# A change to a kernel

A Trainium2 kernel in raw Bass. Each change is traced through the code before it is run; then its result is given, and at the end why.

## The inputs

From the reference program:

~~~python
D_MODEL = 1024
BATCH = 1
SEQ = 512
DEPTH = 1
DEC_BATCH = 8
DEC_SEQ = 4
PAST_LEN = 512
PAGE_SIZE = 128
ATTN_W = D_MODEL // 2
POOL_W = D_MODEL - ATTN_W
HEAD_DIM = 64
QK_HEAD = 2 * HEAD_DIM
VAL_DIM = 2 * HEAD_DIM
N_HEADS = ATTN_W // VAL_DIM
QK_W = N_HEADS * QK_HEAD
POOL_WINDOWS = (2, 4, 8, 16)
N_POOL_GROUPS = len(POOL_WINDOWS)
POOL_GROUP_W = POOL_W // N_POOL_GROUPS
POOL_BUF = max(POOL_WINDOWS) - 1
IN_W = POOL_W + 2 * QK_W + N_HEADS * VAL_DIM
MIX_W = POOL_W + N_HEADS * VAL_DIM
N_EXPERTS = 32
TOP_K = 4
D_FF = D_MODEL
SWIGLU_LIMIT = 7.0
SWIGLU_ALPHA = 1.702
EXPERT_BLOCK = 128
Q_BLOCK = 128
RMS_EPS = 1e-6
NEG_INF = -1e30
kernel_name = 'hymba_pool_diffattn_moe_step'
_drawn_inputs = setup_inputs
def setup_inputs(seed: int = 0) -> dict:
    key = jax.random.key(seed)
    ks = jax.random.split(key, 26)
    f32 = jnp.float32
    n_pages = PAST_LEN // PAGE_SIZE
    n_used = DEC_BATCH * n_pages
    n_phys = n_used + max(1, n_used // 4)
    def nrm(k, shape, s):
        return jax.random.normal(k, shape, f32) * s
    page_table = jax.random.permutation(ks[5], n_phys)[:n_used].reshape(DEC_BATCH, n_pages).astype(jnp.int32)
    return {
        'x_prompt': nrm(ks[0], (BATCH, SEQ, D_MODEL), 1.0),
        'x_sample': nrm(ks[1], (DEC_BATCH, DEC_SEQ, D_MODEL), 1.0),
        'state_pool': nrm(ks[2], (DEPTH, DEC_BATCH, POOL_BUF, POOL_W), 1.0),
        'cache_k': nrm(ks[3], (DEPTH, n_phys, PAGE_SIZE, N_HEADS, QK_HEAD), 1.0),
        'cache_v': nrm(ks[4], (DEPTH, n_phys, PAGE_SIZE, N_HEADS, VAL_DIM), 1.0),
        'page_table': page_table,
        'norm1_g': 1.0 + nrm(ks[6], (DEPTH, D_MODEL), 0.02),
        'w_in': nrm(ks[7], (DEPTH, D_MODEL, IN_W), D_MODEL ** -0.5),
        'pool_w': nrm(ks[8], (DEPTH, N_POOL_GROUPS, POOL_GROUP_W, POOL_GROUP_W), POOL_GROUP_W ** -0.5),
        'pool_scale': 1.0 + nrm(ks[9], (DEPTH, POOL_W), 0.1),
        'lambda_q1': nrm(ks[10], (DEPTH, HEAD_DIM), 0.1),
        'lambda_k1': nrm(ks[11], (DEPTH, HEAD_DIM), 0.1),
        'lambda_q2': nrm(ks[12], (DEPTH, HEAD_DIM), 0.1),
        'lambda_k2': nrm(ks[13], (DEPTH, HEAD_DIM), 0.1),
        'subln_g': 1.0 + nrm(ks[14], (DEPTH, VAL_DIM), 0.02),
        'w_out': nrm(ks[15], (DEPTH, MIX_W, D_MODEL), MIX_W ** -0.5),
        'norm2_g': 1.0 + nrm(ks[16], (DEPTH, D_MODEL), 0.02),
        'router_w': nrm(ks[17], (DEPTH, D_MODEL, N_EXPERTS), D_MODEL ** -0.5),
        'router_b': nrm(ks[18], (DEPTH, N_EXPERTS), 0.01),
        'w1': nrm(ks[19], (DEPTH, N_EXPERTS, D_MODEL, 2 * D_FF), D_MODEL ** -0.5),
        'b1': nrm(ks[20], (DEPTH, N_EXPERTS, 2 * D_FF), 0.01),
        'w2': nrm(ks[21], (DEPTH, N_EXPERTS, D_FF, D_MODEL), D_FF ** -0.5),
        'b2': nrm(ks[22], (DEPTH, N_EXPERTS, D_MODEL), 0.01),
        'normf_g': 1.0 + nrm(ks[23], (D_MODEL,), 0.02),
    }
def setup_inputs(seed=0):
    import zlib
    import numpy as np
    out = dict(_drawn_inputs(seed))
    spreads = {}
    factors = {'lambda_q1': 3.948, 'b1': 8.0, 'b2': 8.0, 'normf_g': 2.903}
    for name, (base, spread) in spreads.items():
        noise = np.random.default_rng([zlib.crc32(name.encode()), seed]).standard_normal(out[name].shape)
        drawn = base * np.exp(spread * noise) if base else spread * noise
        out[name] = jnp.asarray(drawn.astype(out[name].dtype))
    for name, factor in factors.items():
        out[name] = (out[name] * factor).astype(out[name].dtype)
    return out
~~~

## The kernel

This version passes the check below. Parts that the changes do not touch are left out, as marked.

~~~python
from contextlib import ExitStack
import numpy as np
import concourse.bass as bass
from concourse import mybir
ALU = mybir.AluOpType
ACT = mybir.ActivationFunctionType
F32 = mybir.dt.float32
F32R = mybir.dt.float32r
I32 = mybir.dt.int32
U32 = mybir.dt.uint32
AX = mybir.AxisListType.X
P = 128
D = 1024
# ... lines 14 to 18 left out
NT = len(TILES)
# ... lines 20 to 25 left out
NE = 32
TOPK = 4
KT = D // P
EPS = 1e-6
LAMBDA_INIT = 0.2
LIMIT = 7.0
ALPHA = 1.702
# ... lines 33 to 39 stand in the diff
PRO = 12
TABLE = NE + 3
SPARE = NE + 2
# ... lines 43 to 47 left out
A_H, A_XG, A_OH = 0, 5120, 6144
A_ACT, A_G, A_SIG, A_L, A_Y, A_TMP = 7168, 8192, 9216, 10240, 11264, 12288
# ... lines 50 to 104 left out
UNITS = units()
LAST_UNIT = [max(i for i, u in enumerate(UNITS) if u[0] == c) + 1 for c in range(8)]
def build(nc, a):
# ... lines 108 to 113 left out
    with ExitStack() as ctx:
# ... lines 115 to 118 left out
        raw = sb("raw", [P, RAW, CH])
# ... lines 120 to 128 left out
        st = sb("stats", [P, 64])
# ... lines 130 to 146 left out
        def A(at, *shape):
            n = int(np.prod(shape))
            v = ar[:, at:at + n]
# ... lines 150 to 157 left out
        rbias, lgt, sel, oh4, kv4 = A(A_RT, NE), A(A_RT + 32, NE), A(A_RT + 64, NT, NE), A(A_RT + 224, 4, NE), A(A_RT + 352, 4, NE)
        tri, ones = A(A_TRI, P), A(A_TRI + P, P)
        iota = cst[:, C_IOTA:C_IOTA + 640]
# ... lines 161 to 175 stand in the diff
        q_blk, s_smp, p_t, o_ts = A(A_QB, 32, 32), A(A_S, 2, 544), A(A_PT, 2, 5, 64), A(A_OTS, 128)
        h_res, xg, onehot = A(A_H, NT, D), A(A_XG, D), A(A_OH, NT, P)
        act, glu, sig, lin, y_sb, tmp = (A(v, D) for v in (A_ACT, A_G, A_SIG, A_L, A_Y, A_TMP))
        g2, h2_t, h2, rw = A(A_G2, D), A(A_H2T, 2, D), A(A_H2, 2, D), A(A_RW, KT, NE)
        junk = A(A_ACT, D)
# ... lines 181 to 187 left out
        s_raw = [sem(f"raw_loaded{i}") for i in range(RAW)]
        s_hi, s_lo = sem("hi_done"), sem("lo_done")
        s_pad, s_ss, s_rt, s_xn, s_tp = sem("pads_zeroed"), sem("squares_summed"), sem("root_done"), sem("xn_done"), sem("xn_transposed")
        s_th, s_tl = sem("xt_hi_done"), sem("xt_lo_done")
        s_dve, s_act_c, s_pool_c = sem("dve_chain"), sem("act_chain"), sem("pool_chain")
        s_bh, s_lam, s_lame = sem("bias_rounded"), sem("lambda_dots"), sem("lambda_exps")
        s_z, s_ze = sem("z_unit_done"), sem("z_unit_out")
# ... lines 195 to 203 left out
        s_xr, s_w, s_he = sem("x_reloaded"), sem("w_out_unit"), sem("h_unit")
# ... lines 205 to 211 left out
        s_g, s_s, s_l, s_t, s_ac = sem("glu_clamped"), sem("sigmoid_done"), sem("lin_clamped"), sem("gated"), sem("act_done")
# ... lines 213 to 215 left out
        s_gf, s_fs, s_fr, s_fo = sem("gf_loaded"), sem("final_squares"), sem("final_root"), sem("final_done")
# ... lines 217 to 220 left out
        def first(m):
            return PRO + W1C + PER * (m - 1)
        def second(m):
            return PRO + W1C + PER * m + W1C
        EXTRA = PRO + PER * NE
        assert EXTRA % RAW == 0 and EXTRA % RING == 0 and PRO % RAW == 0
        def slot_count(g, off):
            return g * 2, off
        class Chunks:
            def __init__(self, base, step):
                self.base, self.step = base, step
            def raw_slot(self, j):
                return (self.base + j) % RAW
            def slot(self, j):
                return (self.base + j) % RING
# ... lines 236 to 242 stand in the diff
            with eng.If(most > P):
                ran = eng.alloc_register("blocks_ran")
                eng.reg_mov(ran, 0)
                with eng.Fori(0, NE) as e:
                    many = eng.value_load(cnt[0:1, bass.ds(e, 1)], min_val=0, max_val=NTOK)
                    with eng.Fori(0, 4) as r:
                        with eng.If(many > r * P + P):
                            body(e, r, eng.snap(ran, min_val=0, max_val=NTOK * TOPK // P))
# ... lines 251 to 253 left out
        def _(sp):
            def load_x(t):
                src, r = x_in[t]
                n = TILES[t][1]
                if t >= 2:
# ... lines 259 to 276 stand in the diff
                sp.dma_start(ar[rows, 2 * D:3 * D], a["b2"][0]).then_inc(s_cst, 16)
            for i, n in enumerate(("lambda_q1", "lambda_k1", "lambda_q2", "lambda_k2")):
                sp.dma_start(lamv[:, i * HD:(i + 1) * HD], a[n].to_broadcast([P, HD])).then_inc(s_cst, 16)
            sp.dma_start(gsub, a["subln_g"].to_broadcast([P, P])).then_inc(s_cst, 16)
            with nc.allow_non_contiguous_dma("512 words"):
                sp.dma_start(psc[:], a["pool_scale"][0].rearrange("(g p) -> p g", p=P)).then_inc(s_cst, 16)
# ... lines 283 to 294 stand in the diff
            sp.wait_ge(s_cst, 16 * 13)
            def load_pages(cache, b, parity, signal):
                for n in range(PAGES):
                    pg = sp.value_load(pt[0:1, bass.ds(b * PAGES + n, 1)], min_val=0, max_val=a[cache].shape[1] - 1)
                    sp.dma_start(page[:, PAGES * parity + n, :],
# ... lines 300 to 306 stand in the diff
                    load_pages("cache_k", bb * 2 + b, b, s_pg[b])
            for b in range(2):
# ... lines 309 to 315 left out
            for t in range(NT):
                src, r = x_in[t]
                n = TILES[t][1]
                sp.dma_start(h_res[0:n, t, :], src[r:r + n, :]).then_inc(s_xr, 16)
            sp.dma_start(g2, a["norm2_g"].to_broadcast([P, D])).then_inc(s_late2, 16)
            sp.dma_start(rbias, a["router_b"].to_broadcast([P, NE])).then_inc(s_late2, 16)
            sp.dma_start(ar[:, A_TRI:A_TRI + 2 * P], a["c_tri"]).then_inc(s_late2, 16)
            sp.dma_start(rw, a["router_w"][0].rearrange("(k p) e -> p k e", p=P)).then_inc(s_late2, 16)
            def load_expert(ck, j, e, k, second_half):
                if second_half:
                    src = a["w2"][0][bass.ds(e, 1), 256 * k:256 * k + 256, :].rearrange("a (k p) n -> p (a k) n", p=P)
                    dst = raw[:, ck.raw_slot(j), :].rearrange("p (k n) -> p k n", k=2)
                else:
                    src = a["w1"][0][bass.ds(e, 1), P * k:P * k + P, :].rearrange("a p n -> (a p) n")
                    dst = raw[:, ck.raw_slot(j), :]
# ... lines 331 to 338 stand in the diff
                for j in range(PER):
                    sp.wait_ge(s_lo, ck.number(j) - RAW + 1)
                    if j < W1C:
                        load_expert(ck, j, n + 1, j, False)
                    else:
                        load_expert(ck, j, n, j - W1C, True)
# ... lines 345 to 347 left out
            tail = Chunks(PRO + W1C + PER * (NE - 1), 0)
            for j in range(W2C):
                sp.wait_ge(s_lo, tail.number(j) - RAW + 1)
                load_expert(tail, j, NE - 1, j, True)
            sp.wait_ge(s_tab, 3)
            def further(e, r, i):
                ck = Chunks(EXTRA, i)
                for j in range(PER):
                    sp.wait_ge(s_lo, ck.number(j) - RAW + 1)
                    load_expert(ck, j, e, j % W1C, j >= W1C)
                sp.wait_ge(s_sca, i * 16 + 16 * (NE + 1))
                sp.sem_inc(s_carry, 1)
            further_blocks(sp, further)
# ... lines 361 to 367 stand in the diff
                    sp.wait_ge(s_fo, t - 1)
                sp.dma_start(ar[0:n, 5120 + 4096 * (t % 2):5120 + 4096 * (t % 2) + 4096], y_rows[r:r + n, :]).then_inc(s_fy[t % 2], 16)
            y_out = [(a["y_prompt"].rearrange("b t d -> (b t) d"), 128 * t) for t in range(4)] + [(a["y_sample"].rearrange("b t d -> (b t) d"), 0)]
            for t, (r, n) in enumerate(TILES):
                sp.wait_ge(s_fo, t + 1)
                dst, o = y_out[t]
                sp.dma_start(dst[o:o + n, :], raw[0:n, t // 2, D * (t % 2):D * (t % 2) + D]).then_inc(s_out, 16)
# ... lines 375 to 377 left out
        def _(pool):
# ... lines 379 to 383 left out
            pool.wait_ge(s_ze, LAST_UNIT[1])
            pool.dma_start(a["new_pool_prompt"][0, 0], u_nat[P - BUF:P, 3, :]).then_inc(s_ust, 16)
# ... lines 386 to 390 left out
            pool.wait_ge(s_ze, LAST_UNIT[5])
            store(k_nat, "new_k_prompt", "new_k_sample")
            pool.wait_ge(s_ze, LAST_UNIT[7])
# ... lines 394 to 409 left out
            def alone():
                pool.sem_inc(s_carry, 1)
            def make_onehot(m, column, rows, chain):
                if not isinstance(m, int) or m > 0:
                    pool.wait_ge(s_ix, m)
                alone()
# ... lines 416 to 418 left out
                alone()
# ... lines 420 to 422 left out
            def gather(m, column, chain, before):
                pool.wait_ge(s_ixe, m + 1)
                if not isinstance(m, int) or m > 0:
                    pool.wait_ge(s_xt, before)
                    pool.wait_ge(s_gat, m * 16)
                alone()
                pool.tensor_copy(idx_g[:], idx[:, bass.ds(column, 1), 0]).then_inc(s_pool_c, 1)
                pool.wait_ge(s_pool_c, chain + 3)
                alone()
                pool.indirect_dma_start(out=xg, out_offset=None, in_=h2_dram,
                                        in_offset=bass.IndirectOffsetOnAxis(ap=idx_g[:, 0:1], axis=0),
                                        bounds_check=NTOK - 1, oob_is_err=False).then_inc(s_gat, 16)
            def gated(m, half):
                cols = slice(512 * half, 512 * half + 512)
                pool.wait_ge(s_s, m * 2 + (half + 1))
                pool.tensor_tensor(tmp[:, cols], glu[:, cols], sig[:, cols], ALU.mult).then_inc(s_t, 1)
                pool.wait_ge(s_t, m * 2 + (half + 1))
# ... lines 440 to 446 stand in the diff
                alone()
                pool.tensor_copy(idx_s[:], idx[:, bass.ds(column, 1), 1]).then_inc(s_pool_c, 1)
                pool.wait_ge(s_pool_c, chain + 1)
                pool.wait_ge(s_ye, m + 1)
                alone()
# ... lines 452 to 472 left out
            def further(e, r, i):
                chain = i * 5 + (4 * NE + 8)
                pool.wait_ge(s_ix, i + (NE + 2))
                alone()
                pool.tensor_copy(slots, iota[:, bass.ds(r * P + P, P)]).then_inc(s_pool_c, 1)
                make_onehot(i + (NE + 2), e, slots, chain)
                gather(i + (NE + 2), SPARE, chain, i + (NE + 1))
                for half in range(2):
                    gated(i + NE, half)
                scatter(i + NE, SPARE, chain + 3)
# ... lines 483 to 486 left out
        def _(act_e):
            def gate_exp(t):
# ... lines 489 to 504 stand in the diff
                    act_e.wait_ge(s_tp, t)
                act_e.activation(xn[0:n, :], x_buf[0:n, t % 2, :], ACT.Square, accum_out=st[0:n, 2 + t:3 + t]).then_inc(s_ss, 1)
                act_e.wait_ge(s_dve, 2 * t + 1)
                act_e.activation(st[0:n, 8 + t:9 + t], st[0:n, 8 + t:9 + t], ACT.Sqrt).then_inc(s_rt, 1)
                act_e.wait_ge(s_tp, t + 1)
                if t == 0:
# ... lines 511 to 517 stand in the diff
            act_e.wait_ge(s_lam, 1)
            act_e.activation(st[:, 16:18], st[:, 14:16], ACT.Exp).then_inc(s_lame, 1)
            act_e.wait_ge(s_bh, 2)
            for i, (c, kind, t, part) in enumerate(UNITS):
                act_e.wait_ge(s_z, i + 1)
# ... lines 523 to 527 left out
                else:
                    n = TILES[t][1]
                    col = 256 * (c % 2)
                    dst = {"u": u_nat, "k": k_nat, "v": v_nat}[kind]
# ... lines 532 to 540 stand in the diff
                    act_e.wait_ge(s_po, g - 1)
                act_e.activation(d_t[g % 2][:, 0:512], ps[:, 2 * (g % 2), :], ACT.Copy)
                act_e.activation(d_t[g % 2][:, 512:544], ps[:, 2 * (g % 2) + 1, 0:32], ACT.Copy).then_inc(s_de, 1)
# ... lines 544 to 557 left out
            def o_hi(i, n):
                act_e.wait_ge(s_ot, i + 1)
                src = ps[:, 7, :].rearrange("p (h c) -> p h c", c=P)[:, :, 0:n]
                act_e.activation(t_hi[:, 4:8, P * i:P * i + n], src, ACT.Copy).then_inc(s_oh_, 1)
# ... lines 562 to 567 left out
            for i in range(17):
                if i < 16:
                    nk = P * (i // 4 + 1)
                    act_e.wait_ge(s_mx, i + 1)
                    for c in range(2):
                        w = pr[:, 2 * (i % 2) + c, 0:nk]
                        e = act_e.activation(w, w, ACT.Exp, bias=st[:, 20 + 2 * (i % 2) + c:21 + 2 * (i % 2) + c],
                                             accum_out=st[:, 24 + 2 * (i % 2) + c:25 + 2 * (i % 2) + c])
# ... lines 576 to 584 left out
            for m in range(NB * H):
# ... lines 586 to 588 left out
                act_e.activation(kt_s[:, m % 3, :], ps[:, m % 3, :], ACT.Copy).then_inc(s_kc, 1)
            for t in range(2):
                act_e.wait_ge(s_smx, t + 1)
                act_e.activation(s_smp[:, t, :], s_smp[:, t, :], ACT.Exp, bias=st[:, 32 + t:33 + t], accum_out=st[:, 34 + t:35 + t]).then_inc(s_se, 1)
            act_e.wait_ge(s_vb, NB)
# ... lines 594 to 600 stand in the diff
                act_e.activation(junk[0:n, :], h_res[0:n, t, :], ACT.Square, accum_out=st[0:n, 36 + t:37 + t]).then_inc(s_n2, 1)
                act_e.wait_ge(s_n2, t + 1)
# ... lines 603 to 605 left out
            for t, (_, n) in enumerate(TILES):
# ... lines 607 to 609 left out
                src = ps[:, 4 + 2 * (t % 2):6 + 2 * (t % 2), :].rearrange("p b (k c) -> p (b k) c", c=P)[:, :, 0:n]
                act_e.activation(h2_t[:, t % 2, :].rearrange("p (k c) -> p k c", c=P)[:, :, 0:n], src, ACT.Copy).then_inc(s_h2e, 1)
                if t >= 1:
                    gate_exp(t - 1)
# ... lines 614 to 620 stand in the diff
                act_e.activation(dst, src, ACT.Copy).then_inc(done, 1)
            def selector(dst, e):
                return act_e.activation(dst[:], cst[0:2 * NE, bass.ds(C_EYE + e, 1)].to_broadcast([2 * NE, P]), ACT.Copy)
            def sigmoid(m, half):
                cols = slice(512 * half, 512 * half + 512)
                act_e.wait_ge(s_g, m * 2 + (half + 1))
                if not isinstance(m, int) or m > 0:
                    act_e.wait_ge(s_ac, m * 2)
                act_e.activation(sig[:, cols], glu[:, cols], ACT.Sigmoid, scale=ALPHA).then_inc(s_s, 1)
            def y_out(m, done):
                act_e.wait_ge(s_pc, done)
# ... lines 632 to 652 stand in the diff
                for j in range(j0, 4):
                    expert_hi(ck, j)
                    if j == 2 and not (isinstance(n, int) and n == 0):
                        y_out(n - 1, ck.number(0) - PRO)
# ... lines 657 to 671 stand in the diff
            for j in range(3):
                expert_hi(tail, j)
            y_out(NE - 2, tail.number(0) - PRO)
            rows_hi(NE - 1, s_at, s_ah, act_hi)
            selector(sel_w2, NE - 1).then_inc(s_bs, 1)
            expert_hi(tail, 3)
            y_out(NE - 1, PER * NE)
            act_e.wait_ge(s_tab, 3)
            def further(e, r, i):
# ... lines 681 to 684 left out
                for j in range(W1C):
                    expert_hi(ck, j)
# ... lines 687 to 689 left out
                for j in range(W1C, PER):
                    expert_hi(ck, j)
                y_out(i + NE, ck.number(PER) - PRO)
                act_e.wait_ge(s_sca, i * 16 + 16 * (NE + 1))
                act_e.sem_inc(s_carry, 1)
# ... lines 695 to 701 stand in the diff
        def _(v):
            chain = [0]
            def link(ins):
                chain[0] += 1
                ins.then_inc(s_dve, 1)
                v.wait_ge(s_dve, chain[0])
            def split_lo(slot_raw, slot, hi_done):
# ... lines 709 to 715 stand in the diff
                link(v.tensor_scalar(st[0:n, 8 + t:9 + t], st[0:n, 2 + t:3 + t], 1.0 / D, EPS, ALU.mult, ALU.add))
                v.wait_ge(s_rt, t + 1)
                link(v.reciprocal(st[0:n, 2 + t:3 + t], st[0:n, 8 + t:9 + t]))
                v.scalar_tensor_tensor(out=xn[0:n, :], in0=x_buf[0:n, t % 2, :], scalar=st[0:n, 2 + t:3 + t], in1=g1[0:n, :],
                                       op0=ALU.mult, op1=ALU.mult).then_inc(s_xn, 1)
# ... lines 721 to 727 stand in the diff
            v.scalar_tensor_tensor(out=bias_r[:], in0=bias_r[:].bitcast(F32), scalar=cst[0:2 * NE, C_NEGM:C_NEGM + 1],
                                   in1=ar[0:2 * NE, 0:3 * D], op0=ALU.mult, op1=ALU.add).then_inc(s_bh, 1)
            lv = lamv.rearrange("p (a b n) -> p a b n", a=2, b=2)
            link(v.tensor_tensor(lv[:, :, 0, :], lv[:, :, 0, :], lv[:, :, 1, :], ALU.mult))
            v.tensor_reduce(st[:, 14:16], lv[:, :, 0, :], AX, ALU.add).then_inc(s_lam, 1)
# ... lines 733 to 735 left out
            link(v.tensor_scalar(st[:, 18:19], cst[:, C_M1:C_M1 + 1], neglam, cst[:, C_M0:C_M0 + 1], ALU.mult, ALU.add))
            link(v.tensor_scalar(gsub, gsub, 1.0 - LAMBDA_INIT, None, ALU.mult))
            def k_out(hp):
                v.wait_ge(s_kt, hp + 1)
                for hh in range(2):
# ... lines 741 to 752 stand in the diff
                v.scalar_tensor_tensor(out=t_lo[:, g, 0:512], in0=ps[:, b, :], scalar=psc[:, g:g + 1],
                                       in1=t_hi[:, g, 0:512].bitcast(F32), op0=ALU.mult, op1=ALU.subtract)
                v.scalar_tensor_tensor(out=t_lo[:, g, 512:544], in0=ps[:, b + 1, 0:32], scalar=psc[:, g:g + 1],
                                       in1=t_hi[:, g, 512:544].bitcast(F32), op0=ALU.mult, op1=ALU.subtract).then_inc(s_pl, 1)
            def o_norm(i, n):
                src = ps[0:n, 6, :].rearrange("p (h c) -> p h c", c=P)
# ... lines 759 to 762 left out
                link(v.tensor_tensor(o_sq[0:n], o_nat[0:n], o_nat[0:n], ALU.mult))
                link(v.tensor_reduce(st[0:n, 28:32], o_sq[0:n].rearrange("p (h c) -> p h c", c=P), AX, ALU.add))
                v.tensor_scalar(st[0:n, 28:32], st[0:n, 28:32], 1.0 / P, EPS, ALU.mult, ALU.add).then_inc(s_os, 1)
                v.wait_ge(s_or, i + 1)
                link(v.reciprocal(st[0:n, 28:32], st[0:n, 28:32]))
                link(v.tensor_tensor(ov, src, st[0:n, 28:32].unsqueeze(2).to_broadcast([n, 4, P]), ALU.mult))
                v.tensor_tensor(ov, ov, gsub[0:n].unsqueeze(1).to_broadcast([n, 4, P]), ALU.mult).then_inc(s_on, 1)
            def o_lo(i, n):
                v.wait_ge(s_oh_, i + 1)
                src = ps[:, 7, :].rearrange("p (h c) -> p h c", c=P)[:, :, 0:n]
                v.tensor_tensor(t_lo[:, 4:8, P * i:P * i + n], src, t_hi[:, 4:8, P * i:P * i + n].bitcast(F32), ALU.subtract).then_inc(s_ol, 1)
            def bias_max(i):
# ... lines 775 to 784 left out
                v.tensor_scalar(st[:, 20 + p2:22 + p2], st[:, 20 + p2:22 + p2], -1.0, None, ALU.mult).then_inc(s_mx, 1)
            def weights(i):
# ... lines 787 to 794 left out
                v.scalar_tensor_tensor(out=aa[:, i % 2, 0:nk], in0=pr[:, p2 + 1, 0:nk], scalar=st[:, 25 + p2:26 + p2],
                                       in1=aa[:, i % 2, 0:nk], op0=ALU.mult, op1=ALU.add).then_inc(s_a, 1)
# ... lines 797 to 819 left out
            for t in range(2):
# ... lines 821 to 823 left out
                link(v.scalar_tensor_tensor(out=s_smp[:, t, 512:544], in0=dist_s[:, 512 + 32 * t:544 + 32 * t], scalar=cst[:, C_SLOPE:C_SLOPE + 1],
                                            in1=ps[:, 3 + 3 * t, 0:32], op0=ALU.mult, op1=ALU.add))
                link(v.tensor_reduce(st[:, 32 + t:33 + t], s_smp[:, t, :], AX, ALU.max))
                v.tensor_scalar(st[:, 32 + t:33 + t], st[:, 32 + t:33 + t], -1.0, None, ALU.mult).then_inc(s_smx, 1)
                v.wait_ge(s_se, t + 1)
                link(v.reciprocal(st[:, 34 + t:35 + t], st[:, 34 + t:35 + t]))
                link(v.tensor_tensor(st[:, 34 + t:35 + t], st[:, 34 + t:35 + t], st[:, 18:19], ALU.mult))
                v.tensor_scalar(s_smp[:, t, :], s_smp[:, t, :], st[:, 34 + t:35 + t], None, ALU.mult).then_inc(s_sa, 1)
                v.wait_ge(s_ptr, t + 1)
                w = ps[:, 0 + t, :].rearrange("p (k x c q) -> p k x c q", k=4, c=2, q=NS)
                for k in range(4):
                    link(v.tensor_copy(p_t[:, t, k, :].rearrange("p (x q) -> p x q", q=NS), w[:, k, :, 0, :]))
                    v.tensor_tensor(p_t[:, t, k, :].rearrange("p (x q) -> p x q", q=NS), p_t[:, t, k, :].rearrange("p (x q) -> p x q", q=NS), w[:, k, :, 1, :], ALU.add)
# ... lines 837 to 839 left out
                v.tensor_tensor(pn, pn, w[:, :, 1, :], ALU.add).then_inc(s_pe, 1)
            v.wait_ge(s_o6, 1)
            o_norm(4, 32)
            o_lo(4, 32)
            v.wait_ge(s_xr, 16 * NT)
# ... lines 845 to 852 stand in the diff
            start = Chunks(PRO, 0)
            v.wait_ge(s_late2, 64)
            link(v.memset(sel, 0.0))
            for t, (_, n) in enumerate(TILES):
                v.wait_ge(s_n2, t + 1)
                v.tensor_scalar(st[0:n, 36 + t:37 + t], st[0:n, 36 + t:37 + t], 1.0 / D, EPS, ALU.mult, ALU.add).then_inc(s_r2, 1)
            def norm2(t):
# ... lines 860 to 865 left out
                v.scalar_tensor_tensor(out=h2[0:n, t % 2, :], in0=h_res[0:n, t, :], scalar=st[0:n, 36 + t:37 + t], in1=g2[0:n, :],
                                       op0=ALU.mult, op1=ALU.mult).then_inc(s_h2, 1)
            def choose(t):
# ... lines 869 to 872 left out
                v.tensor_tensor(lgt[0:n], ps[0:n, t % 2, 0:NE], rbias[0:n], ALU.add).then_inc(s_lge, 1)
                v.wait_ge(s_lge, t + 1)
                link(v.max(top[0:n], lgt[0:n]))
                v.tensor_scalar(st[0:n, 44:45], top[0:n, 0:1], -1.0, None, ALU.mult).then_inc(s_gm, 1)
# ... lines 877 to 888 left out
                v.tensor_scalar(gate[0:n, t, :], gate[0:n, t, :], st[0:n, 46:47], None, ALU.mult).then_inc(s_sel, 1)
# ... lines 890 to 903 left out
            def expert_lo(ck, j):
                split_lo(ck.raw_slot(j), ck.slot(j), ck.number(j + 1))
            def indices(m, column, link_at):
                v.wait_ge(s_ix, m + 1)
                v.tensor_scalar(unused[:], ps[:, 6, 0:2], 0.0, UNUSED, ALU.is_equal, ALU.mult).then_inc(s_dve, 1)
                v.wait_ge(s_dve, link_at + 1)
                v.scalar_tensor_tensor(out=idx[:, bass.ds(column, 1), :].rearrange("p a b -> p (a b)"), in0=ps[:, 6, 0:2], scalar=-1.0, in1=unused[:],
                                       op0=ALU.add, op1=ALU.add).then_inc(s_ixe, 1)
            def rows_lo(m, hi_sem, done, dst, dst_hi):
                v.wait_ge(hi_sem, m + 1)
                src = ps[:, 6:8, :].rearrange("p b (k c) -> p (b k) c", c=P)
                v.tensor_tensor(dst, src, dst_hi.bitcast(F32), ALU.subtract).then_inc(done, 1)
            def clamp(m, half, w1_done):
                cols = slice(512 * half, 512 * half + 512)
                src = ps[:, 2 * half:2 * half + 2, :].rearrange("p b (n two) -> p two (b n)", two=2)
                v.wait_ge(s_pc, w1_done)
# ... lines 920 to 966 stand in the diff
            for j in range(3):
# ... lines 968 to 984 stand in the diff
                v.wait_ge(s_sca, i * 16 + 16 * (NE + 1))
                v.sem_inc(s_carry, 1)
            further_blocks(v, further)
            v.wait_ge(s_gf, 16)
            v.wait_ge(s_ol, NT)
            cf = s_fc
            for t, (_, n) in enumerate(TILES):
                v.wait_ge(s_fy[t % 2], 16 * (t // 2 + 1))
                rows = ar[:, 5120 + 4096 * (t % 2):5120 + 4096 * (t % 2) + 4096].rearrange("p (k d) -> p k d", k=TOPK)
                for k in range(TOPK):
                    e = v.scalar_tensor_tensor(out=h_res[0:n, t, :], in0=rows[0:n, k, :], scalar=gate[0:n, t, k:k + 1],
                                               in1=h_res[0:n, t, :], op0=ALU.mult, op1=ALU.add)
# ... lines 997 to 1000 left out
                v.wait_ge(s_fr, 2 * t + 1)
                v.tensor_scalar(st[0:n, 50 + t:51 + t], st[0:n, 50 + t:51 + t], 1.0 / D, EPS, ALU.mult, ALU.add).then_inc(s_fs, 1)
                v.wait_ge(s_fr, 2 * t + 2)
# ... lines 1004 to 1010 stand in the diff
            for t, (_, n) in enumerate(TILES):
                pe.wait_ge(s_xn, t + 1)
                if t >= 2:
                    pe.wait_ge(s_tl, t - 1)
                for k in range(KT):
                    last = pe.transpose(ps[:, 2 * (t % 2) + k // 4, P * (k % 4):P * (k % 4) + n], xn[0:n, P * k:P * k + P], ident[0:n, 0:n])
# ... lines 1017 to 1022 left out
            def k_transposes(hp):
                pe.wait_ge(s_ze, LAST_UNIT[4 + hp])
                if hp:
                    pe.wait_ge(s_kte, 1)
                for hh in range(2):
                    cols = slice(P * (2 * hp + hh), P * (2 * hp + hh) + P)
                    for t in range(4):
                        pe.transpose(ps[:, 2 * hh, P * t:P * t + P], k_nat[:, t, cols], ident)
                    last = pe.transpose(ps[:, 2 * hh + 1, 0:32], k_nat[0:32, 4, cols], ident[0:32, 0:32])
                last.then_inc(s_kt, 1)
            wv = [[r[:, s, :].rearrange("p (k n) -> p k n", k=KT) for s in range(RING)] for r in (hi, lo)]
            for i, (c, kind, t, part) in enumerate(UNITS):
                pe.wait_ge(s_lo, c + 1)
# ... lines 1036 to 1042 stand in the diff
                        last = three(ps[:, bank, 0:n], [y[:, k, P * t:P * t + P] for y in w],
                                     [y[:, k, 512 * part:512 * part + n] for y in (t_hi, t_lo)], k == 0, k == KT - 1)
                    else:
                        last = three(ps[:, bank, 0:256], [y[:, k, P * t:P * t + P] for y in (t_hi, t_lo)],
                                     [y[:, k, :] for y in w], k == 0, k == KT - 1)
                last.then_inc(s_z, 1)
                if i + 1 == LAST_UNIT[5]:
                    k_transposes(0)
                if i + 1 == LAST_UNIT[6]:
                    k_transposes(1)
            def diff(g):
# ... lines 1054 to 1056 left out
                ch = slice(P * g, P * g + P)
                for j in range(4):
                    out = ps[:, b, P * j:P * j + P]
                    if j:
                        pe.matmul(out, u_nat[:, j - 1, ch], band[:, g, 2, :], start=True, stop=False)
                    pe.matmul(out, u_nat[:, j, ch], band[:, g, 1 if j else 0, :], start=not j, stop=True)
                pe.matmul(ps[:, b + 1, 0:32], state[0:NB * BUF, ch], sband[0:NB * BUF, g, 0, :], start=True, stop=False)
                pe.matmul(ps[:, b + 1, 0:32], u_smp[0:32, ch], sband[0:32, g, 1, :], start=False, stop=True).then_inc(s_d, 1)
            def linear(g):
# ... lines 1066 to 1070 left out
                pe.matmul(ps[:, b + 1, 0:32], pw[:, g, :], d_t[g % 2][:, 512:544], start=True, stop=True).then_inc(s_po, 1)
# ... lines 1072 to 1143 left out
            for b in range(NB):
# ... lines 1145 to 1147 left out
                for h in range(H):
                    x = NS * (H * (b % 4) + h)
                    out = ps[:, 7, 32 * h + NS * b:32 * h + NS * b + NS]
                    for k in range(PAGES):
                        pe.matmul(out, page[:, PAGES * (b % 2) + k, P * h:P * h + P], p_t[:, t, k, x:x + NS], start=k == 0, stop=False)
# ... lines 1153 to 1159 left out
            pe.wait_ge(s_ol, NT)
            for i in range(20):
                c, t = i // 5, i % 5
# ... lines 1163 to 1169 stand in the diff
                last.then_inc(s_w, 1)
            pe.wait_ge(s_late2, 64)
            pe.wait_ge(s_he, 20)
            def router(t):
# ... lines 1174 to 1178 left out
                for k in range(KT):
                    last = pe.matmul(ps[0:n, t % 2, 0:NE], hv[:, k, 0:n], rw[:, k, :], start=k == 0, stop=k == KT - 1)
                last.then_inc(s_lg, 1)
            for t, (_, n) in enumerate(TILES):
# ... lines 1183 to 1185 left out
                for k in range(KT):
# ... lines 1187 to 1205 left out
            def row_transposes(src, wait, value, done):
# ... lines 1207 to 1216 left out
            def expert_chunk(ck, j, lhs, k, banks, first_k, bias):
                pe.wait_ge(s_lo, ck.number(j + 1))
                tiles = 4 // banks
                base_bank = 0 if banks == 4 else 4
                for kk in range(tiles):
                    row = tiles * k + kk
                    for q, (l, r) in enumerate(((0, hi), (0, lo), (1, hi))):
                        for b in range(banks):
                            at = 512 * (banks * kk + b)
# ... lines 1226 to 1232 left out
            def w1(ck, j, m, selected, rows_ready):
                if j == 0:
                    pe.wait_ge(s_xl, rows_ready)
                    if not isinstance(m, int) or m > 0:
                        pe.wait_ge(s_l, m * 2)
# ... lines 1238 to 1260 left out
            def body(n):
                ck = Chunks(PRO + W1C, n)
                for j in range(W1C):
                    if j == 2:
                        act_transposes(n)
                    if j == 4:
                        pe.wait_ge(s_al, n + 1)
                        index_product(n + 3)
                    if j == 6:
                        pe.wait_ge(s_ixe, n + 4)
                        x_transposes(n + 2, n + 3)
                    w1(ck, j, n + 1, n + 2, n + 2)
                for j in range(W1C, PER):
                    w2(ck, j, n, n + 2)
# ... lines 1275 to 1318 left out
~~~

## The check

Each version is built for the chip and then run in the instruction-level simulator with its race detector on. The run must end, and the outputs must be finite and agree with the reference within bounds. A version can fail by a data race, a semaphore race, a deadlock, NaN or inf, wrong values, a read of memory that it has not written, or a refusal by the build. The simulator fills memory that was never written with NaN and refuses most reads of bytes that still belong to an earlier tile.

## Change 1, to the kernel above

~~~diff
--- before.py
+++ after.py
@@ -33,7 +33,7 @@
 WINDOWS = (2, 4, 8, 16)
 SLOPES = [2.0 ** (-8.0 * (h + 1) / H) for h in range(H)]
 MASKED = 1e34
-RAW, RING = 6, 3
+RAW, RING = 4, 4
 CH = 2048
 W1C, W2C = 8, 4
 PER = W1C + W2C
@@ -161,15 +161,15 @@
         v_nat, q_t, k_t = A(A_V, NT, 512), A(A_QT, H, NTOK), A(A_KT, H, NTOK)
         dist, dist_s = A(A_DIST, 512), A(A_DIST + 512, 576)
         k_nat, u_smp = A(A_KN, NT, 512), A(A_US, 512)
-        u_nat = raw[:, 5, :].rearrange("p (t n) -> p t n", t=4)
+        u_nat = raw[:, 3, :].rearrange("p (t n) -> p t n", t=4)
         band = A(A_BAND, 4, 3, P)
         sband = A(A_BAND + 1536, 4, 2, 32)
-        x_buf = raw[:, 3, :].rearrange("p (a n) -> p a n", a=2)
-        xn, g1 = raw[:, 4, 0:D], raw[:, 4, D:2 * D]
-        state, pw = raw[:, 3, 0:512], raw[:, 3, 512:1024].rearrange("p (g n) -> p g n", g=4)
-        d_t = [raw[:, 3, 1024:1568], raw[:, 4, 0:544]]
-        page = raw[:, 3:5, :].rearrange("p s (a n) -> p (s a) n", a=4)
-        kt_s = raw[:, 5, 0:1536].rearrange("p (a n) -> p a n", a=3)
+        x_buf = raw[:, 1, :].rearrange("p (a n) -> p a n", a=2)
+        xn, g1 = raw[:, 2, 0:D], raw[:, 2, D:2 * D]
+        state, pw = raw[:, 1, 0:512], raw[:, 1, 512:1024].rearrange("p (g n) -> p g n", g=4)
+        d_t = [raw[:, 1, 1024:1568], raw[:, 2, 0:544]]
+        page = raw[:, 1:3, :].rearrange("p s (a n) -> p (s a) n", a=4)
+        kt_s = raw[:, 3, 0:1536].rearrange("p (a n) -> p a n", a=3)
         pr = A(A_P, 4, 512)
         aa, at_sb = A(A_A, 2, 512), A(A_AT, 2, 512)
         o_nat, o_sq = A(A_ON, 512), A(A_SQ, 512)
@@ -236,7 +236,7 @@
             def number(self, j):
                 return self.step * PER + (self.base + j)
             def loaded(self, j):
-                before = 4 if self.raw_slot(j) < 3 else 0
+                before = PRO if self.raw_slot(j) == 0 else 0
                 return self.step * (16 * PER // RAW) + 16 * (before + (self.base + j - PRO) // RAW + 1)
         def further_blocks(eng, body):
             most = eng.value_load(cnt[0:1, NE:NE + 1], min_val=0, max_val=NTOK)
@@ -259,18 +259,16 @@
                     sp.wait_ge(s_xn, t - 1)
                 sp.dma_start(x_buf[0:n, t % 2, :], src[r:r + n, :]).then_inc(s_x[t % 2], 16)
             def load_pro(g):
-                if g >= 3:
-                    sp.wait_ge(s_lo, g - 2)
+                if g:
+                    sp.wait_ge(s_lo, g)
                 src = w_in[:, :, 256 * g:256 * g + 256] if g < 8 else w_out[:, :, 256 * (g - 8):256 * (g - 8) + 256]
-                sp.dma_start(raw[:, g % 3, :].rearrange("p (k n) -> p k n", k=KT), src).then_inc(s_raw[g % 3], 16)
+                sp.dma_start(raw[:, 0, :].rearrange("p (k n) -> p k n", k=KT), src).then_inc(s_raw[0], 16)
             load_x(0)
             sp.dma_start(g1, a["norm1_g"].to_broadcast([P, D])).then_inc(s_g1, 16)
             load_x(1)
             sp.dma_start(cst[:], a["c_misc"]).then_inc(s_g1, 16)
             load_pro(0)
             load_x(2)
-            load_pro(1)
-            load_pro(2)
             for half in range(2):
                 rows = slice(NE * half, NE * half + NE)
                 sp.dma_start(ar[rows, 0:2 * D], a["b1"][0]).then_inc(s_cst, 16)
@@ -283,12 +281,14 @@
             sp.dma_start(pt[:], a["page_table"].rearrange("b n -> (b n)").rearrange("(a n) -> a n", a=1)).then_inc(s_cst, 16)
             sp.dma_start(ar[:, A_DIST:A_DIST + 1088], a["c_dist"]).then_inc(s_cst, 16)
             sp.dma_start(ar[:, A_BAND:A_BAND + 1792], a["c_band"]).then_inc(s_cst, 16)
-            for t in (3, 4):
-                load_x(t)
+            load_pro(1)
+            load_x(3)
+            load_pro(2)
+            load_x(4)
             sp.wait_ge(s_xn, NT)
             sp.dma_start(state[0:NB * BUF, :], a["state_pool"][0].rearrange("b t n -> (b t) n")).then_inc(s_late, 16)
             sp.dma_start(pw, a["pool_w"][0].rearrange("g c e -> c g e")).then_inc(s_late, 16)
-            for g in range(3, 11):
+            for g in range(3, PRO):
                 load_pro(g)
             sp.wait_ge(s_po, 4)
             sp.wait_ge(s_ust, 32)
@@ -300,7 +300,6 @@
                                  a[cache][0][bass.ds(pg, 1)].rearrange("a t h d -> (a t) (h d)")).then_inc(signal, 16)
             for b in range(2):
                 load_pages("cache_k", b, b, s_pg[b])
-            load_pro(11)
             with sp.Fori(1, NB // 2) as bb:
                 for b in range(2):
                     sp.wait_ge(s_kp, bb * 8 + (H * (b + 1) - 8))
@@ -331,8 +330,8 @@
                 return sp.dma_start(dst, src).then_inc(s_raw[ck.raw_slot(j)], 16)
             start = Chunks(PRO, 0)
             for j in range(W1C):
-                if start.raw_slot(j) < 3 or j >= RAW:
-                    sp.wait_ge(s_lo, PRO + j - (3 if j < 3 else RAW) + 1)
+                if j >= RAW:
+                    sp.wait_ge(s_lo, PRO + j - RAW + 1)
                 load_expert(start, j, 0, j, False)
             def body_loads(n):
                 ck = Chunks(PRO + W1C, n)
@@ -361,7 +360,7 @@
             sp.wait_ge(s_pc, PER * NE)
             sp.wait_ge(s_gat, 16 * (NE + 2))
             sp.wait_ge(s_sca, 16 * NE)
-            sp.dma_start(raw[:, 5, 0:D], a["normf_g"].rearrange("(a n) -> a n", a=1).to_broadcast([P, D])).then_inc(s_gf, 16)
+            sp.dma_start(raw[:, 3, 0:D], a["normf_g"].rearrange("(a n) -> a n", a=1).to_broadcast([P, D])).then_inc(s_gf, 16)
             y_rows = y_dram.rearrange("(t k) d -> t (k d)", k=TOPK)
             for t, (r, n) in enumerate(TILES):
                 if t >= 2:
@@ -440,7 +439,8 @@
                 pool.wait_ge(s_l, m * 2 + (half + 1))
                 if not isinstance(m, int) or m > 0:
                     pool.wait_ge(s_at, m)
-                pool.tensor_tensor(act[:, cols], tmp[:, cols], lin[:, cols], ALU.mult).then_inc(s_ac, 1)
+                pool.scalar_tensor_tensor(out=act[:, cols], in0=lin[:, cols], scalar=1.0, in1=tmp[:, cols],
+                                          op0=ALU.add, op1=ALU.mult).then_inc(s_ac, 1)
             def scatter(m, column, chain):
                 if not isinstance(m, int) or m > 0:
                     pool.wait_ge(s_sca, m * 16)
@@ -489,16 +489,13 @@
                 n = TILES[t][1]
                 act_e.wait_ge(s_gm, t + 1)
                 act_e.activation(gate[0:n, t, :], top[0:n, 0:4], ACT.Exp, bias=st[0:n, 44:45], accum_out=st[0:n, 45:46]).then_inc(s_ge, 1)
-            def split_hi(slot_raw, slot, loaded, number):
+            def split_hi(slot_raw, slot, loaded):
                 act_e.wait_ge(s_raw[slot_raw], loaded)
                 act_e.activation(hi[:, slot, :], raw[:, slot_raw, :], ACT.Copy).then_inc(s_hi, 1)
             def pro_hi(g):
-                if g >= 3:
-                    if g <= 10:
-                        act_e.wait_ge(s_z, LAST_UNIT[g - 3])
-                    else:
-                        act_e.wait_ge(s_w, 5 * (g - 10))
-                split_hi(g % 3, g % 3, 16 * (g // 3 + 1), g)
+                if g >= RING:
+                    act_e.wait_ge(s_z, LAST_UNIT[g - RING])
+                split_hi(0, g % RING, 16 * (g + 1))
             for t, (_, n) in enumerate(TILES):
                 act_e.wait_ge(s_x[t % 2], 16 * (t // 2 + 1))
                 if t >= 1:
@@ -511,7 +508,7 @@
                     act_e.wait_ge(s_pad, 1)
                 src = ps[:, 2 * (t % 2):2 * (t % 2) + 2, :].rearrange("p b (k c) -> p (b k) c", c=P)[:, :, 0:n]
                 act_e.activation(t_hi[:, :, P * t:P * t + n], src, ACT.Copy).then_inc(s_th, 1)
-                if t < 3:
+                if t < RING:
                     pro_hi(t)
             act_e.wait_ge(s_cst, 16 * 13)
             act_e.activation(bias_r[:], ar[0:2 * NE, 0:3 * D], ACT.Copy).then_inc(s_bh, 1)
@@ -532,9 +529,7 @@
                     dst = u_smp[0:n, col:col + 256] if kind == "u" and t == 4 else dst[0:n, t, col:col + 256]
                     act_e.activation(dst, ps[0:n, bank, 0:256], ACT.Copy).then_inc(s_ze, 1)
                 if i + 1 in LAST_UNIT:
-                    g = LAST_UNIT.index(i + 1) + 3
-                    if g < 11:
-                        pro_hi(g)
+                    pro_hi(LAST_UNIT.index(i + 1) + RING)
             def pool_diff(g):
                 act_e.wait_ge(s_d, g + 1)
                 if g >= 2:
@@ -594,7 +589,6 @@
             act_e.activation(o_ts, ps[:, 7, 0:P], ACT.Copy).then_inc(s_oe, 1)
             o_root(4, 32)
             o_hi(4, 32)
-            pro_hi(11)
             start = Chunks(PRO, 0)
             for t, (_, n) in enumerate(TILES):
                 act_e.wait_ge(s_he, 15 + t + 1)
@@ -614,7 +608,7 @@
             gate_exp(4)
             def expert_hi(ck, j):
                 act_e.wait_ge(s_pc, ck.number(j) - PRO - RING + 1)
-                split_hi(ck.raw_slot(j), ck.slot(j), ck.loaded(j), None)
+                split_hi(ck.raw_slot(j), ck.slot(j), ck.loaded(j))
             def rows_hi(m, src_sem, done, dst):
                 act_e.wait_ge(src_sem, m + 1)
                 src = ps[:, 6:8, :].rearrange("p b (k c) -> p (b k) c", c=P)
@@ -632,21 +626,19 @@
                 if not isinstance(m, int) or m > 0:
                     act_e.wait_ge(s_sca, m * 16)
                 act_e.activation(y_sb, ps[:, 4:6, :].rearrange("p b n -> p (b n)"), ACT.Copy).then_inc(s_ye, 1)
-            for j in range(3):
-                if j == 0:
-                    act_e.wait_ge(s_w, 20)
-                split_hi(start.raw_slot(j), start.slot(j), start.loaded(j), None)
+            act_e.wait_ge(s_w, 20)
+            for j in range(RING):
+                split_hi(start.raw_slot(j), start.slot(j), start.loaded(j))
             rows_hi(0, s_xt, s_xh, x_hi)
             selector(sel_w1, 0).then_inc(s_bs, 1)
-            for j in range(3, W1C):
+            for j in range(RING, W1C):
                 expert_hi(start, j)
             head = Chunks(PRO + W1C, 0)
-            expert_hi(head, 0)
-            expert_hi(head, 1)
+            for j in range(4):
+                expert_hi(head, j)
             act_e.wait_ge(s_pc, W1C)
             rows_hi(1, s_xt, s_xh, x_hi)
             sigmoid(0, 0)
-            expert_hi(head, 2)
             sigmoid(0, 1)
             def body(n, j0=0):
                 ck = Chunks(PRO + W1C, n)
@@ -657,15 +649,13 @@
                 rows_hi(n, s_at, s_ah, act_hi)
                 selector(sel_w1, n + 1)
                 selector(sel_w2, n).then_inc(s_bs, 1)
-                for j in range(4, 10):
+                for j in range(4, PER):
                     expert_hi(ck, j)
                 act_e.wait_ge(s_pc, ck.number(W1C) - PRO)
                 rows_hi(n + 2, s_xt, s_xh, x_hi)
                 sigmoid(n + 1, 0)
-                expert_hi(ck, 10)
                 sigmoid(n + 1, 1)
-                expert_hi(ck, 11)
-            body(0, 3)
+            body(0, 4)
             with act_e.Fori(1, NE - 1) as n:
                 body(n)
             tail = Chunks(PRO + W1C + PER * (NE - 1), 0)
@@ -695,7 +685,7 @@
             further_blocks(act_e, further)
             for t, (_, n) in enumerate(TILES):
                 act_e.wait_ge(s_fs, 2 * t + 1)
-                act_e.activation(raw[0:n, 3 + t % 2, 0:D], h_res[0:n, t, :], ACT.Square, accum_out=st[0:n, 50 + t:51 + t]).then_inc(s_fr, 1)
+                act_e.activation(raw[0:n, 3, D:2 * D], h_res[0:n, t, :], ACT.Square, accum_out=st[0:n, 50 + t:51 + t]).then_inc(s_fr, 1)
                 act_e.wait_ge(s_fs, 2 * t + 2)
                 act_e.activation(st[0:n, 50 + t:51 + t], st[0:n, 50 + t:51 + t], ACT.Sqrt).then_inc(s_fr, 1)
         @block.vector
@@ -709,7 +699,7 @@
                 v.wait_ge(s_hi, hi_done)
                 v.tensor_tensor(lo[:, slot, :], raw[:, slot_raw, :], hi[:, slot, :].bitcast(F32), ALU.subtract).then_inc(s_lo, 1)
             def pro_lo(g):
-                split_lo(g % 3, g % 3, g + 1)
+                split_lo(0, g % RING, g + 1)
             v.wait_ge(s_g1, 32)
             for t, (_, n) in enumerate(TILES):
                 v.wait_ge(s_ss, t + 1)
@@ -721,7 +711,7 @@
                 v.wait_ge(s_th, t + 1)
                 src = ps[:, 2 * (t % 2):2 * (t % 2) + 2, :].rearrange("p b (k c) -> p (b k) c", c=P)[:, :, 0:n]
                 v.tensor_tensor(t_lo[:, :, P * t:P * t + n], src, t_hi[:, :, P * t:P * t + n].bitcast(F32), ALU.subtract).then_inc(s_tl, 1)
-                if t < 3:
+                if t < RING:
                     pro_lo(t)
             v.wait_ge(s_cst, 16 * 13)
             v.wait_ge(s_bh, 1)
@@ -741,12 +731,12 @@
                     v.tensor_copy(k_t[:, 2 * hp + hh, 0:512], ps[:, 2 * hh, :])
                     last = v.tensor_copy(k_t[:, 2 * hp + hh, 512:544], ps[:, 2 * hh + 1, 0:32])
                 last.then_inc(s_kte, 1)
-            for g in range(3, 9):
+            for g in range(RING, 10):
                 pro_lo(g)
             k_out(0)
-            pro_lo(9)
+            pro_lo(10)
             k_out(1)
-            pro_lo(10)
+            pro_lo(11)
             for g in range(4):
                 v.wait_ge(s_ph, g + 1)
                 b = 4 + 2 * (g % 2)
@@ -845,8 +835,6 @@
             for i in range(20):
                 c, t = i // 5, i % 5
                 n = TILES[t][1]
-                if i == 5:
-                    pro_lo(11)
                 v.wait_ge(s_w, i + 1)
                 dst = h_res[0:n, t, 256 * c:256 * c + 256]
                 v.tensor_tensor(dst, ps[0:n, i % 4, 0:256], dst, ALU.add).then_inc(s_he, 1)
@@ -920,47 +908,37 @@
                 if not isinstance(m, int) or m > 0:
                     v.wait_ge(s_ac, m * 2)
                 v.tensor_scalar(glu[:, cols], src[:, 0, :], LIMIT, None, ALU.min).then_inc(s_g, 1)
-                v.tensor_scalar(lin[:, cols], src[:, 1, :], LIMIT, -LIMIT, ALU.min, ALU.max).then_inc(s_dve, 1)
-            def lin_plus(m, half, link_at):
-                cols = slice(512 * half, 512 * half + 512)
-                v.wait_ge(s_dve, link_at)
-                v.tensor_scalar(lin[:, cols], lin[:, cols], 1.0, None, ALU.add).then_inc(s_l, 1)
+                v.tensor_scalar(lin[:, cols], src[:, 1, :], LIMIT, -LIMIT, ALU.min, ALU.max).then_inc(s_l, 1)
             base = chain[0]
             indices(0, 0, base)
-            for j in range(3):
+            for j in range(RING):
                 expert_lo(start, j)
             rows_lo(0, s_xh, s_xl, x_lo, x_hi)
             indices(1, 1, base + 1)
-            for j in range(3, W1C):
+            for j in range(RING, W1C):
                 expert_lo(start, j)
             head = Chunks(PRO + W1C, 0)
-            expert_lo(head, 0)
-            expert_lo(head, 1)
+            for j in range(3):
+                expert_lo(head, j)
             clamp(0, 0, W1C)
+            clamp(0, 1, W1C)
+            expert_lo(head, 3)
             rows_lo(1, s_xh, s_xl, x_lo, x_hi)
-            lin_plus(0, 0, base + 3)
-            expert_lo(head, 2)
-            clamp(0, 1, W1C)
-            lin_plus(0, 1, base + 4)
-            indices(2, 2, base + 4)
+            indices(2, 2, base + 2)
             def body(n, j0=0):
                 ck = Chunks(PRO + W1C, n)
-                at = n * 3 + (base + 5)
                 for j in range(j0, 4):
                     expert_lo(ck, j)
                 rows_lo(n, s_ah, s_al, act_lo, act_hi)
                 expert_lo(ck, 4)
-                indices(n + 3, n + 3, at)
-                for j in range(5, 10):
+                indices(n + 3, n + 3, n + (base + 3))
+                for j in range(5, 11):
                     expert_lo(ck, j)
                 clamp(n + 1, 0, ck.number(W1C) - PRO)
+                clamp(n + 1, 1, ck.number(W1C) - PRO)
+                expert_lo(ck, 11)
                 rows_lo(n + 2, s_xh, s_xl, x_lo, x_hi)
-                lin_plus(n + 1, 0, at + 2)
-                expert_lo(ck, 10)
-                clamp(n + 1, 1, ck.number(W1C) - PRO)
-                lin_plus(n + 1, 1, at + 3)
-                expert_lo(ck, 11)
-            body(0, 3)
+            body(0, 4)
             with v.Fori(1, NE - 1) as n:
                 body(n)
             tail = Chunks(PRO + W1C + PER * (NE - 1), 0)
@@ -968,17 +946,15 @@
                 expert_lo(tail, j)
             rows_lo(NE - 1, s_ah, s_al, act_lo, act_hi)
             expert_lo(tail, 3)
-            after = base + 5 + 3 * (NE - 1)
+            after = base + NE + 2
             def further(e, r, i):
                 ck = Chunks(EXTRA, i)
-                at = i * 3 + after
-                indices(i + (NE + 2), SPARE, at)
+                indices(i + (NE + 2), SPARE, i + after)
                 rows_lo(i + (NE + 1), s_xh, s_xl, x_lo, x_hi)
                 for j in range(W1C):
                     expert_lo(ck, j)
                 for half in range(2):
                     clamp(i + NE, half, ck.number(W1C) - PRO)
-                    lin_plus(i + NE, half, at + 2 + half)
                 rows_lo(i + NE, s_ah, s_al, act_lo, act_hi)
                 for j in range(W1C, PER):
                     expert_lo(ck, j)
@@ -1004,7 +980,7 @@
                 v.reciprocal(st[0:n, 50 + t:51 + t], st[0:n, 50 + t:51 + t]).then_inc(cf, 1)
                 v.wait_ge(cf, 4 * t + 4)
                 v.scalar_tensor_tensor(out=raw[0:n, t // 2, D * (t % 2):D * (t % 2) + D], in0=h_res[0:n, t, :], scalar=st[0:n, 50 + t:51 + t],
-                                       in1=raw[0:n, 5, 0:D], op0=ALU.mult, op1=ALU.mult).then_inc(s_fo, 1)
+                                       in1=raw[0:n, 3, 0:D], op0=ALU.mult, op1=ALU.mult).then_inc(s_fo, 1)
         @block.tensor
         def _(pe):
             pe.wait_ge(s_g1, 32)
@@ -1036,7 +1012,7 @@
                 if i >= 4:
                     pe.wait_ge(s_ze, i - 3)
                 bank = 4 + i % 4
-                w = [wv[0][c % 3], wv[1][c % 3]]
+                w = [wv[0][c % RING], wv[1][c % RING]]
                 for k in range(KT):
                     if kind == "q":
                         n = 512 if part == 0 else 32
@@ -1163,7 +1139,7 @@
                 pe.wait_ge(s_lo, 8 + c + 1)
                 if i >= 4:
                     pe.wait_ge(s_he, i - 3)
-                w = [wv[0][(8 + c) % 3], wv[1][(8 + c) % 3]]
+                w = [wv[0][(8 + c) % RING], wv[1][(8 + c) % RING]]
                 for k in range(KT):
                     last = three(ps[:, i % 4, 0:256], [y[:, k, P * t:P * t + P] for y in (t_hi, t_lo)],
                                  [y[:, k, :] for y in w], k == 0, k == KT - 1)
~~~

### Trace

1. Hunks in order.
- Constants: `RAW, RING = 4, 4`, so the fp32 staging has 4 slots and the hi/lo rings 4.
- Views: `u_nat` and `kt_s` move to raw slot 3, `x_buf`, `state`, `pw` and `d_t[0]` to slot 1, `xn`, `g1` and `d_t[1]` to slot 2, `page` to slots 1 to 2.
- `loaded`: `PRO` earlier loads counted for slot 0 only.
- SP: every `load_pro(g)` goes to slot 0 and signals `s_raw[0]`, waiting `s_lo >= g`; calls 1 and 2 move after the constants and alternate with `load_x(3)` and `load_x(4)`; `load_pro(11)` joins `range(3, PRO)`.
- SP: expert loads lose the `< 3` wait; the normf vector goes to slot 3.
- Pool: the final product becomes `scalar_tensor_tensor` with add 1.0.
- ScalarE: `split_hi`, `pro_hi`, `t < RING`, the expert order and the Square scratch.
- VectorE: `pro_lo`, `t < RING`, later ranges, `lin_plus` removed, `s_dve` counts, normf read.
- TensorE: ring index `% RING`.

2. Counts of `loaded`. PRO = 12, PER = 12, NE = 32, EXTRA = 12 + 384 = 396. 396 % 4 = 0 and 12 % 4 = 0, so the assert holds. For `start`, j = 0: slot 0, 16·(12 + 0 + 1) = 208, which is twelve prologue loads plus one. For j = 1: slot 1, 16. For j = 4: slot 0, 16·(12 + 1 + 1) = 224. The step term is 16·12/4 = 48, three loads per slot per body. These agree.

3. Prologue by hand. TILES has four prompt tiles and one sample tile (`y_out` lists five), so NT = 5. SP issues `load_x(0)`, g1, `load_x(1)`, cst and `load_pro(0)`, then `load_x(2)`, which waits `s_xn >= 1`.
ScalarE tile 0: Square, Sqrt, `t_hi`, then `pro_hi(0)`, which waits `s_raw[0] >= 16`; `load_pro(0)` has no wait, so this proceeds. VectorE tile 0 raises `s_xn` to 1, then `pro_lo(0)` raises `s_lo` to 1.

4. SP then sends the constants, and `load_pro(1)` waits `s_lo >= 1`: met by step 3. ScalarE tile 1 `pro_hi(1)` waits `s_raw[0] >= 32`: met. `load_x(3)` waits `s_xn >= 2`, raised in VectorE's tile 1 before its `pro_lo(1)`. `load_pro(2)` waits `s_lo >= 2`: met after tile 1. Tile 2's `pro_hi(2)` waits 48: met. `load_x(4)` waits `s_xn >= 3`, raised in tile 2. So far all progress.

5. Is chunk 3 loaded in time for tile 3? With RING = 4 the line `if t < RING: pro_hi(t)` now runs `pro_hi(3)` inside tile 3. It is `split_hi(0, 3, 16 * 4)`, hence `act_e.wait_ge(s_raw[0], 64)`. The fourth increment of 16 comes from `load_pro(3)`.
On SP the printed order is `load_x(4)`, then `sp.wait_ge(s_xn, NT)`, then state and pw, then `for g in range(3, PRO): load_pro(g)`. So `load_pro(3)` is issued only once `s_xn` is 5.

6. Can `s_xn` reach 5 without it? The fifth increment is VectorE's tile 4 `scalar_tensor_tensor(out=xn ...)`. That needs `s_ss >= 5`, from ScalarE's tile 4 Square, which stands after `pro_hi(3)` in ScalarE's own stream. VectorE itself stops in tile 3 at `pro_lo(3)`, which waits `s_hi >= 4`, raised only by `pro_hi(3)`.
The ring is therefore: ScalarE waits for SP's load 3, SP waits for `s_xn` 5, VectorE waits for `s_hi` 4, ScalarE again. `s_xn` stands at 4.

7. Could another DMA lift `s_raw[0]` to 64? The only other printed issuers are `load_expert` calls, all later in SP's stream. The Trainium skill says any semaphore wait of a DMA happens on the issuing sequencer before dispatch, so the SP loads behind the blocked wait never start. SP's code from `load_x(4)` to `load_pro(3)` is printed whole, with no earlier call for chunk 3. Before the change `t < 3` covered only chunks 0 to 2, all loaded before that wait, so the passing code had no such ring.

8. Does anything fail before that point? In the prologue, slot 0 is rewritten by `load_pro(g)` after `s_lo >= g`, when both the copy and the subtraction of chunk g-1 are done. `x_buf` (slot 1) and `xn`/`g1` (slot 2, separate halves) do not touch slot 0. Reload of `x_buf` keeps its `s_xn` wait. No race there.

9. Remaining places. Ring reuse: `pro_hi(g)` for g >= 4 waits `LAST_UNIT[g - 4]`, and the unit loop calls g = 4 to 11; consistent with `c % RING`.
The first expert load into slot 0 has no own `s_lo >= 12` wait; whether earlier SP waits imply it rests partly on omitted lines 309 to 315.

10. Pool instruction: out `act`, ins `lin` and `tmp`, all SBUF, scalar 1.0, so no PSUM is touched, which keeps the GpSimd rule. (lin + 1)·tmp equals the old product. The Trainium skill does not say whether this form is refused on GpSimd; nothing printed refuses it.

11. `s_dve` counts: with `lin_plus` and the clamp's increment gone, each `indices` adds one. Calls 0, 1, 2 take base, base+1, base+2; body n takes n + base + 3; after n = 0..30 the count is base + 34 = `base + NE + 2`. Right.

12. Final phase: normf in slot 3 columns 0:D, Square scratch in D:2D, outputs in slots 0 to 2 (t // 2). Successive scratch writes are separated through `s_fr` and `s_fs`. No overlap.

13. Weighing: the cycle of steps 5 and 6 holds on every schedule and sits in the prologue, ahead of the later open points. The forecast is a deadlock: ScalarE at `s_raw[0] >= 64`, SP at `s_xn >= 5`, VectorE at `s_hi >= 4`.

Verdict before the run: it deadlocks (chance of passing: 2 in 100).

### Result

The version was refused by the build.

~~~text
ValueError: I-1120: Engine Pool is invalid for TensorScalarPtr instruction. Must be DVE. A scalar_tensor_tensor runs only on the Vector engine (DVE), and the compiler refuses the program. Use nc.vector.scalar_tensor_tensor
  line 1285, in program: build(nc, aps)
  line 376, in build: @block.gpsimd
  line 458, in _: gated(0, 0)
  line 442, in gated: pool.scalar_tensor_tensor(out=act[:, cols], in0=lin[:, cols], scalar=1.0, in1=tmp[:, cols],
~~~

## Trying a fix

The build names `gated(0, 0)`: the change turned its last Pool product into `scalar_tensor_tensor`, which the compiler accepts on VectorE only, contrary to step 10. Restoring the plain product alone would lose the add of 1.0 that `lin_plus` made. Pool already runs `tensor_tensor`, so `lin * tmp + tmp` takes two of them. The second reads `act` written by the first, so a completion count must stand between; `s_ac` must rise only after the sum. No other printed Pool line has the refused form. Behind the refusal stands the ring of steps 5 and 6: `pro_hi(3)` needs 64 on `s_raw[0]` before `s_xn` can reach 5. SP must send chunk 3 ahead of that wait, which keeps `t < RING`.

~~~diff
--- before.py
+++ after.py
@@ -211,4 +211,5 @@
         s_pc = sem("chunk_multiplied")
         s_g, s_s, s_l, s_t, s_ac = sem("glu_clamped"), sem("sigmoid_done"), sem("lin_clamped"), sem("gated"), sem("act_done")
+        s_lin_gated = sem("lin_gated")
         s_at, s_ah, s_al = sem("act_transposed"), sem("act_hi_done"), sem("act_lo_done")
         s_ye, s_sca = sem("y_out"), sem("rows_scattered")
@@ -286,8 +287,9 @@
             load_pro(2)
             load_x(4)
+            load_pro(3)
             sp.wait_ge(s_xn, NT)
             sp.dma_start(state[0:NB * BUF, :], a["state_pool"][0].rearrange("b t n -> (b t) n")).then_inc(s_late, 16)
             sp.dma_start(pw, a["pool_w"][0].rearrange("g c e -> c g e")).then_inc(s_late, 16)
-            for g in range(3, PRO):
+            for g in range(4, PRO):
                 load_pro(g)
             sp.wait_ge(s_po, 4)
@@ -440,6 +442,7 @@
                 if not isinstance(m, int) or m > 0:
                     pool.wait_ge(s_at, m)
-                pool.scalar_tensor_tensor(out=act[:, cols], in0=lin[:, cols], scalar=1.0, in1=tmp[:, cols],
-                                          op0=ALU.add, op1=ALU.mult).then_inc(s_ac, 1)
+                pool.tensor_tensor(act[:, cols], tmp[:, cols], lin[:, cols], ALU.mult).then_inc(s_lin_gated, 1)
+                pool.wait_ge(s_lin_gated, m * 2 + (half + 1))
+                pool.tensor_tensor(act[:, cols], act[:, cols], tmp[:, cols], ALU.add).then_inc(s_ac, 1)
             def scatter(m, column, chain):
                 if not isinstance(m, int) or m > 0:
~~~

Both Pool products are now of a form that the kernel already builds there. The new semaphore rises once per half, so its wait matches, and `s_ac` still releases `tmp`, `lin` and `sig` after their last read. `load_pro(3)` waits only for `s_lo >= 3`, reached in tile 2, so tile 3 gets its 64. Rounding moves slightly. The main remaining risk is the first expert load into slot 0, whose ordering likely rests on left-out SP waits. Chance of passing: 80 in 100.

The patched version passed the check.

The run confirms that the four edits together pass the check; the patched version was not run on a chip. It cures the fault: Pool issues an accepted form, and chunk 3 is sent ahead of the `s_xn` wait. No run took the Pool edits without the `load_pro(3)` hunk, so the deadlock rests on the trace. Given up is the single fused product. `lin_plus` on VectorE could do the add, but that would undo its removal.

## Why change 1 failed

The deciding rule comes from the message: `scalar_tensor_tensor` belongs to VectorE, and a constant scalar does not exempt it. The refusal goes by instruction and engine, while the stream is traced, so no wait or load order was tried. Before the change Pool issued a plain `tensor_tensor` there, and VectorE made the add in `lin_plus`.

On a chip. The build refuses this version, so no program exists and nothing reaches a chip.

The trace in hindsight. Step 10 reached the right line and closed it wrongly. It checked that no operand is in PSUM, then said "nothing printed refuses it", and so let the absence of a rule stand for permission. The printed code gave a warning: every other printed `scalar_tensor_tensor` is called on `v`, while Pool's printed arithmetic in `gated` was `tensor_tensor`. Step 13 then ranked only events of a run, although a refusal by the build precedes them all.

The ring of steps 5 and 6 recounts correctly, but the refused version never ran, so it was not seen.

To carry over. When a change puts an instruction on an engine where the printed kernel never issues it, settle whether that engine may issue it before tracing any wait.
